# A change to a kernel

A Trainium2 kernel in raw Bass. Each change is traced through the code before it is run; then its result is given, and at the end why.

## The inputs

From the reference program:

~~~python
D_MODEL = 1024
BATCH = 1
SEQ = 256
DEPTH = 2
GRID_W = 64
CTX_LEN = 256
CHUNK = 64
SHORT_CONV = 3
GLA_HEADS = 4
GLA_DK = 128
GLA_DV = 256
GLA_GATE_RANK = 16
GLA_GATE_TAU = 16.0
SSD_HEADS = 16
SSD_HEADDIM = 64
SSD_STATE = 128
SSD_GROUPS = 2
DT_MIN = 0.001
DT_MAX = 0.1
CONF_CH = D_MODEL
CONF_KERNEL = 31
GDN_HEADS = 8
GDN_DK = 128
GDN_DV = 128
N_EXPERTS = 16
EC_CAPACITY = 2
EXPERT_FF = D_MODEL
GLA_QK = GLA_HEADS * GLA_DK
GLA_V = GLA_HEADS * GLA_DV
SSD_INNER = SSD_HEADS * SSD_HEADDIM
SSD_BC = SSD_GROUPS * SSD_STATE
GDN_QK = GDN_HEADS * GDN_DK
GDN_V = GDN_HEADS * GDN_DV
AB_SPLITS = (GLA_QK, GLA_QK, GLA_V, GLA_V, 2 * GLA_GATE_RANK, SSD_INNER, SSD_INNER, SSD_BC, SSD_BC, 2 * SSD_HEADS)
IN_AB = 2 * GLA_QK + 2 * GLA_V + 2 * GLA_GATE_RANK + 2 * SSD_INNER + 2 * SSD_BC + 2 * SSD_HEADS
AB_MIX = GLA_V + SSD_INNER
CD_SPLITS = (CONF_CH, CONF_CH, GDN_QK, GDN_QK, GDN_V, GDN_V, 2 * GDN_HEADS, 2 * GDN_HEADS)
CD_MIX = CONF_CH + GDN_V
~~~

The reference program's inputs, by name, type and shape:

~~~text
x: float32 [1, 256, 1024]
c: float32 [1, 1024]
ctx: float32 [1, 256, 1024]
c_ctx: float32 [1024]
mod_w: float32 [2, 1024, 6144]
mod_b: float32 [2, 6144]
norm1_g: float32 [2, 1024]
norm2_g: float32 [2, 1024]
ab_w_in: float32 [1, 1024, 5696]
ab_b_in: float32 [1, 5696]
ab_w_out: float32 [1, 2048, 1024]
ab_b_out: float32 [1, 1024]
gla_w_gate2: float32 [1, 2, 16, 512]
gla_b_gate2: float32 [1, 2, 512]
gla_norm_g: float32 [1, 1024]
ssd_conv_w: float32 [1, 3, 1536]
ssd_conv_b: float32 [1, 1536]
ssd_dt_bias: float32 [1, 2, 16]
ssd_a_log: float32 [1, 2, 16]
ssd_d: float32 [1, 16]
ssd_norm_g: float32 [1, 1024]
cd_w_in: float32 [1, 1024, 6176]
cd_b_in: float32 [1, 6176]
cd_w_out: float32 [1, 2048, 1024]
cd_b_out: float32 [1, 1024]
conf_dw_w: float32 [1, 31, 1024]
conf_dw_b: float32 [1, 1024]
conf_ln_g: float32 [1, 1024]
conf_ln_b: float32 [1, 1024]
gdn_conv_w: float32 [1, 3, 3072]
gdn_a_log: float32 [1, 2, 8]
gdn_dt_bias: float32 [1, 2, 8]
gdn_norm_g: float32 [1, 1024]
moe_router: float32 [2, 1024, 16]
moe_w1: float32 [2, 16, 1024, 1024]
moe_w3: float32 [2, 16, 1024, 1024]
moe_w2: float32 [2, 16, 1024, 1024]
final_norm_g: float32 [1024]
~~~

## The kernel

This version passes the check below. Parts that the changes do not touch are left out, as marked.

~~~python
from contextlib import ExitStack
import concourse.bass as bass
from concourse import mybir
ALU = mybir.AluOpType
ACT = mybir.ActivationFunctionType
F32 = mybir.dt.float32
I32 = mybir.dt.int32
BF16 = mybir.dt.bfloat16
AX = mybir.AxisListType
P = 128
D = 1024
KD = D // P
SEQ = 256
T = 2 * SEQ
NT = T // P
# ... lines 16 to 69 left out
def weight_groups():
# ... lines 71 to 74 left out
    scale, half = mod(0, 1), mod(0, 2)
# ... lines 76 to 95 left out
        for n, (stage, i, dmas) in enumerate(self.groups):
# ... lines 97 to 101 left out
def hybrid_backbone(nc, A, out):
    rg = Ring()
    assert tuple(rg.place[rg.first[f"moe{layer}"]] % RING for layer in range(2)) == MOE_SLOT
    with ExitStack() as ctx:
        def sem(name):
            return ctx.enter_context(nc.semaphore(name))
        def sb(name, shape, dt=F32, stack=ctx):
            return stack.enter_context(nc.sbuf_tensor(name, shape, dt))
        bank01 = ctx.enter_context(nc.psum_tensor("bank01", [P, 2, 512], F32))
        bank23 = ctx.enter_context(nc.psum_tensor("bank23", [P, 2, 512], F32))
        ps = [bank01[:, 0, :], bank01[:, 1, :], bank23[:, 0, :], bank23[:, 1, :]] \
# ... lines 113 to 115 left out
        hT = sb("hT", [P, KD, T])
        cols = sb("cols", [P, NCOLS])
        modT = sb("modT", [P, 2, 12, 4, 2])
# ... lines 119 to 126 stand in the diff
        rstd = sb("rstd", [P, T])
        iota1 = sb("iota1", [P, CAP])
# ... lines 129 to 137 left out
        with ExitStack() as st:
# ... lines 139 to 161 left out
            with ExitStack() as s2:
                zmix = sb("zmix", [P, 8, T], F32, s2)
                xs_t = sb("xs_t", [P, 8, NT, P], F32, s2)
                bmc = sb("bmc", [P, 2, T], F32, s2)
                cmc = sb("cmc", [P, 2, T], F32, s2)
# ... lines 167 to 170 left out
                row1 = sb("row1", [P, T], F32, s2)
                sqb = sb("sqb", [P, T], F32, s2)
# ... lines 173 to 179 stand in the diff
                ws = [hT[:, 4, :], hT[:, 5, :]]
                states = [[s_in[:, 0, :], s_in[:, 1, :]], [s_in[:, 2, :], small[:, :]]]
                squared = [sqb[:, :], hT[:, 4, :], hT[:, 5, :], mrow[:, :]]
# ... lines 183 to 257 left out
        consts_in = sem("consts_in")
        consts_made = sem("consts_made")
        S = {}
        def sg(name):
# ... lines 262 to 267 stand in the diff
                eng.drain().then_inc(sg(name), 1)
        def slot(n):
# ... lines 270 to 273 left out
        def load_experts(sp, first, layer):
            last = 12 * Q - 1
            order = [(gi, q) for gi in range(12 * Q) for q in range(4) if (gi, q) not in SPARE[layer] + EARLY]
            def part(gi, c0, n):
                return A["moe_w"][layer, gi, :, c0:c0 + n]
# ... lines 279 to 281 left out
            def free(gi, q):
                g, k = order[order.index((gi, q)) - 4 * RING]
                if k == 3:
                    sp.wait_ge(w_used, first + g + 1)
# ... lines 286 to 292 stand in the diff
                sp.wait_ge(sg("htok_turned"), 2 * NT)
                sp.dma_start(hT[:, :, :].rearrange("p k t -> p (k t)"), part(RING, 0, 4096)).then_inc(spare_in, 16)
            else:
# ... lines 296 to 303 left out
                sp.dma_start(hT[:, :, 0:SEQ], part(RING, 0, 2048).rearrange("p (k t) -> p k t", t=SEQ)).then_inc(spare_in, 16)
# ... lines 305 to 312 left out
                sp.dma_start(hT[:, :, SEQ:T], part(RING, 2048, 2048).rearrange("p (k t) -> p k t", t=SEQ)).then_inc(spare_in, 16)
# ... lines 314 to 322 left out
        def load_group(sp, n, stage, i):
            s, got = rg.place[n] % RING, landed[n % RING]
            if stage.startswith("mod"):
                layer, r = int(stage[3]), int(stage[4])
                sp.dma_start(ring[:, s, :, :].rearrange("p g n -> p (g n)"), A["mod_w"][layer, r, i]).then_inc(got, 16)
            elif stage in ("gla", "ssd", "cd"):
                w = A["cd_w"] if stage == "cd" else A["ab_w"]
                base, count = {"gla": (0, 25), "ssd": (25, 20), "cd": (0, 49)}[stage]
                m = 1 if stage == "gla" and i == 0 else min(8, count - i)
                sp.dma_start(ring[:, s, :, :].rearrange("p a (b n) -> p (a b) n", b=2)[:, 0:m, :],
                             w[base + i:base + i + m].rearrange("c p n -> p c n")).then_inc(got, 16)
# ... lines 334 to 437 left out
        def norm_tokens(cw, g):
            n = cw // 4
            return slice(T - cw + n * g, T - cw + n * g + n)
# ... lines 441 to 444 left out
                eng.wait_ge(sg("h_ready"), (KD + NORM_ACT * (i - 1) if i else 0) + k + 1)
        def out_scaled_at(layer, c):
# ... lines 447 to 452 stand in the diff
            sp.dma_start(x[:, :, :], A["xT"].rearrange("(k p) t -> p k t", p=P)).then_inc(consts_in, 16)
            for n, (stage, i, dmas) in enumerate(rg.groups):
                if stage in ("moe0", "moe1"):
# ... lines 456 to 469 stand in the diff
            def group_in(n):
                pe.wait_ge(landed[n % RING], rg.landed[n])
            def keep_warm(n, bank):
                for _ in range(n):
                    mm(ps[bank][:, 0:P], ident[:, :], ident[:, :], start=True, stop=True, skip_group_check=True)
            def modulation_rows(layer, r, halves=(0, 1)):
# ... lines 476 to 479 left out
                for kh in halves:
# ... lines 481 to 485 left out
                    for k in range(4):
                        for g in range(4):
                            last = mm(ps[6][32 * g:32 * g + 32, :], act_c[:, 4 * kh + k, :], w[:, g, k, :],
                                      start=(kh == 0 and k == 0), stop=(kh == 1 and k == 3),
                                      tile_position=(0, 32 * g))
# ... lines 491 to 495 left out
            def modulation_turn(layer, r):
# ... lines 497 to 499 left out
                if layer or r:
                    pe.wait_ge(sg("mod_added"), 3 * layer + r)
# ... lines 502 to 539 left out
            def gla_gate(n):
                h, d = n // 2, n % 2
                if n == 0:
                    pe.wait_ge(consts_in, 80)
# ... lines 544 to 659 left out
            def gla():
                def turn_and_match(n, d):
# ... lines 662 to 664 left out
                    for t in range(NT):
                        tt = slice(t * P, (t + 1) * P)
                        last = mm(ps[1][:, tt], K0[d][:, tt], QG[n % 3][:, tt], start=True, stop=True, skip_group_check=True)
                    last.then_inc(sg("gla_att"), 1)
                def direction(h, d, more):
# ... lines 670 to 672 left out
                    for c in range(NC):
                        b = 64 * (c % 2)
                        last = mm(gla_kv_at(c), kdt[b:b + 64, c // 2, :],
                                  g_v[b:b + 64, bass.ds(2 * h, 2), c // 2, :], start=True, stop=True, skip_group_check=True,
                                  tile_position=(b, 0))
# ... lines 678 to 687 left out
                    for c in range(NC):
# ... lines 689 to 691 left out
                        last = mm(ps[6 + c // 4][b:b + 64, 256 * (c // 2 % 2):256 * (c // 2 % 2) + 256],
                                  QG[n % 3][:, 64 * c:64 * c + 64], sS[:, c, :], start=False, stop=True, skip_group_check=True,
                                  tile_position=(0, b))
# ... lines 695 to 704 left out
                for h in range(GH):
# ... lines 706 to 710 left out
                    for e in range(2):
                        for t in range(NT):
                            src = (g_q if t < 2 else g_k)[:, h, (t % 2) * 256 + e * P:(t % 2) * 256 + e * P + P]
                            last = nc.tensor.transpose(ps[2 * (h % 2) + e][:, t * P:(t + 1) * P], src, ident[:, :])
                    last.then_inc(sg("head_turned"), 1)
            def ssd_gates():
                pe.wait_ge(sg("turn_copied"), counts_ssd)
                pe.wait_ge(sg("conv_silu"), 12)
# ... lines 719 to 726 stand in the diff
                    nc.tensor.transpose(ps[0][:, t * P:(t + 1) * P], dtc[:, t * P:(t + 1) * P], ident[:, :])
                    nc.tensor.transpose(ps[1][:, t * P:(t + 1) * P], ac[:, t * P:(t + 1) * P], ident[:, :])
# ... lines 729 to 752 stand in the diff
                    if v:
                        pe.wait_ge(sg("ssd_ws"), v)
                    mm(ps[6], bm_t[:, g, ssd_order(d, i), :], wv[v % 2], start=True, stop=True).then_inc(sg("kv"), 1)
                def item_inter(v):
                    g, d, i = SSD_ITEMS[v]
                    pe.wait_ge(sg("ssd_state"), v + 1)
                    mm(ps[6], cmc[:, g, tiles[ssd_order(d, i + 1)]], states[d][i % 2], start=True, stop=True).then_inc(sg("ssd_inter"), 1)
                def item_add(v):
# ... lines 761 to 764 left out
                    for c in range(4):
                        last = mm(ps[c][:, tiles[ssd_order(d, i + 1)]], ws[v % 2][:, c * P:(c + 1) * P], ident[:, :],
                                  start=(v % 6 == 0), stop=True, skip_group_check=True)
                    last.then_inc(sg("ssd_acc"), 1)
                def outputs(k, q):
# ... lines 770 to 773 left out
                    if k == 4 and q == 0:
                        pe.wait_ge(sg("ssd_skip"), 2)
# ... lines 776 to 797 stand in the diff
                        item_add(SSD_ACC[z])
                    outputs(k, q)
                    if z - 1 in SSD_KV:
# ... lines 801 to 806 stand in the diff
                pe.wait_ge(sg("gate_cums"), 2)
                pe.wait_ge(sg("mod_added"), 5)
                for t in range(NT):
                    nc.tensor.transpose(ps[7][:, t * P:(t + 1) * P], gcb[:, t * P:(t + 1) * P], ident[:, :])
                mm(ps[6][:, 0:256], ones[:, :], albuf2, start=True, stop=True).then_inc(sg("gate_cums_turned"), 1)
            def gdn():
                tiles = [slice(t * P, (t + 1) * P) for t in range(NT)]
                half = [slice(0, 64), slice(64, 128)]
# ... lines 815 to 817 left out
                def level_r(p, l):
# ... lines 819 to 825 left out
                    for d in range(2):
                        for t in range(NT):
                            if l < 6:
                                for hf in ((0, 1), (1, 0))[d]:
                                    r = half[hf]
                                    last = mm(U4[r, d ^ hf, t, :], S[r, d, t, r], H[r, d ^ hf, t, :], start=True, stop=True,
                                              skip_group_check=True, tile_position=(64 * hf, 64 * hf))
                            else:
                                to, of = half[d], half[1 - d]
                                last = mm(U4[to, d, t, :], S[of, d, t, to], H[of, 1, t, :], start=True, stop=True,
                                          skip_group_check=True, tile_position=(64 - 64 * d, 64 * d))
                    last.then_inc(sg("gdn_R"), 1)
                def level_p(p, l):
# ... lines 839 to 846 left out
                    for d in range(2):
                        for t in range(NT):
                            if l < 6:
                                for hf in ((0, 1), (1, 0))[d]:
                                    r, v = half[hf], d ^ hf
                                    last = mm(P4[r, v, t, :], H[r, v, t, :], Rs[r, v, t, :], start=True, stop=True,
                                              skip_group_check=True, tile_position=(64 * hf, 64 * hf))
                            else:
                                r = half[d]
                                last = mm(P4[r, d, t, :], H[r, 0, t, :], Rs[r, d, t, :], start=True, stop=True,
                                          skip_group_check=True, tile_position=(64 * d, 64 * d))
# ... lines 858 to 975 left out
                def fill(it, n):
# ... lines 977 to 1062 left out
            def out_projection_ab():
                def product(v, n):
                    bank, half, k0, right, start = {1: (0, 0, 0, [mixA[:, k, 0:SEQ] for k in range(8)], True),
# ... lines 1066 to 1116 left out
            def route(layer, streams):
                tiles = [t for t in range(NT) if t // 2 in streams]
# ... lines 1119 to 1140 left out
                nc.tensor.transpose(ps[3][:, 0:P], lgT, ident[:, :]).then_inc(sg("logits_turned"), 1)
# ... lines 1142 to 1156 left out
            def experts(layer, streams):
                first = rg.first[f"moe{layer}"]
                def gather(q, b):
                    if q >= Q or b >= 2 * len(streams):
                        return
                    half, s = b // len(streams), streams[b % len(streams)]
# ... lines 1163 to 1191 left out
                def product(q, gi, kh, lhs, banks, ks=range(4)):
# ... lines 1193 to 1198 left out
                    for k in ks:
# ... lines 1200 to 1208 left out
                        for s in streams:
                            for j in range(4):
                                last = mm(ps[banks + s][32 * j:32 * j + 32, :], lhs[s][:, 4 * kh + k, 32 * j:32 * j + 32],
                                          piece(g, k, j), start=(kh == 0 and k == 0), stop=(kh == 1 and k == 3),
                                          tile_position=(0, 32 * j))
# ... lines 1214 to 1234 left out
                def turn_gates(u):
                    if u >= 2 * len(streams):
                        return
                    s, half = streams[u // 2], u % 2
# ... lines 1239 to 1338 left out
        def _(act):
# ... lines 1340 to 1348 left out
            def norm(i, layer, which, cw):
                if i == 0:
                    act.wait_ge(consts_in, 48)
                    for k in range(KD // 2):
                        A_(hT[:, k, T - cw:T], x[:, k, T - cw:T], ACT.Square).then_inc(sg("norm_squared"), 1)
# ... lines 1354 to 1362 left out
                for k in range(NORM_ACT if i else KD):
                    act.wait_ge(sg("norm_scaled"), 8 * i + k + 1)
                    for s in range(2):
# ... lines 1366 to 1368 left out
                        last = A_(hT[:, k, cc], hT[:, k, cc], ACT.Identity, bias=mod(layer, 3 * which, k, s),
                                  scale=afac[:, layer, which, k, s:s + 1])
                    last.then_inc(sg("h_ready"), 1)
            def gla_exps(n):
# ... lines 1373 to 1379 left out
                A_(K1[d], K1[d], ACT.Exp, scale=1.0 / 16).then_inc(sg("gla_exps"), 1)
            def gla_logits(n):
                h, d = n // 2, n % 2
                act.wait_ge(sg("gla_gz"), n + 1)
                A_(gz, ps[6 + n % 2][:, :], ACT.Identity, bias=col("gla_bg", 4 * d + h)).then_inc(sg("gla_z"), 1)
            def gla_softplus(n):
# ... lines 1386 to 1390 left out
                A_(gl, gu, ACT.Ln, bias=1.0).then_inc(sg("gla_lnz"), 1)
# ... lines 1392 to 1397 left out
            def finish_conv(p, dest, conv_bias):
# ... lines 1399 to 1401 left out
                A_(to, conv_sum(p)[:, p["c0"]:T], ACT.Silu, bias=conv_bias(p)).then_inc(sg("conv_silu"), 1)
# ... lines 1403 to 1414 left out
            def project_gla(dest):
                p = PLAN["gla"][0]
                act.wait_ge(sg("proj_done"), 1)
                A_(dest(p), ps[0][:, :], ACT.Identity, bias=p["bias"]).then_inc(sg("proj_evacuated"), 1)
# ... lines 1419 to 1450 left out
            def project(made, dest, conv_bias=None, between=None):
                waiting = None
                for j, p in enumerate(made):
                    bank, c0 = ps[p["no"] % 4], p["c0"]
                    act.wait_ge(sg("proj_done"), p["no"] + 1 - 4 * len(PAIRS))
                    if p["how"] == "conv":
# ... lines 1457 to 1462 left out
                        A_(conv_pad(p)[:, s0:2, 1:SEQ + 1], bank[:, c0:T].rearrange("p (s t) -> p s t", t=SEQ), ACT.Identity,
                           bias=p["bias"]).then_inc(sg("proj_evacuated"), 1)
                        act.drain().then_inc(sg("conv_in"), 1)
                    elif p["how"] in ("gate", "glu"):
# ... lines 1467 to 1469 left out
                        A_(gsig[i % 2] if p["how"] == "gate" else gval[i % 2], bank[:, SEQ:T],
                           ACT.Sigmoid if p["how"] == "gate" else ACT.Identity, bias=p["bias"]).then_inc(sg("proj_evacuated"), 1)
                        if p["how"] == "glu":
                            act.drain().then_inc(sg("glu_in"), 1)
                    else:
                        A_(dest(p), bank[:, c0:T], ACT.Silu if p["how"] == "silu" else ACT.Identity,
                           bias=p["bias"]).then_inc(sg("proj_evacuated"), 1)
# ... lines 1477 to 1485 left out
            def gate_softplus(j):
# ... lines 1487 to 1490 left out
                if j == 30:
# ... lines 1492 to 1494 left out
                    A_(ekd, ekd, ACT.Exp).then_inc(sg("gate_exps"), 1)
# ... lines 1496 to 1505 left out
                if j == 6:
                    act.wait_ge(sg("sp_abs"), 2)
                    A_(alogx[0:64, :], cols[0:64, COL_AT["gdn_alog"]:COL_AT["gdn_alog"] + 1], ACT.Exp)
                    A_(g_u[0:64, :], g_u[0:64, :], ACT.Exp, scale=-1.0).then_inc(sg("sp_u"), 1)
# ... lines 1510 to 1512 left out
            def gdn():
# ... lines 1514 to 1534 left out
                def decay(n, d):
# ... lines 1536 to 1543 left out
                    A_(e, e, ACT.Exp, scale=-1.0).then_inc(sg("gdn_E"), 1)
# ... lines 1545 to 1608 left out
                for k in range(KD):
                    act.wait_ge(sg("conf_scaled"), k + 1)
                    A_(conf[:, k, :], conf[:, k, :], ACT.Silu, bias=col("conf_bb", k), scale=col("conf_g", k)).then_inc(sg("conf_done"), 1)
# ... lines 1612 to 1629 left out
            def route(layer, streams):
                n = 2 * len(streams)
                for m in range(2 * n):
# ... lines 1633 to 1635 left out
                    if m == 1:
                        act.wait_ge(sg("logits_shifted"), layer + 1)
                        A_(aff[:, NT - n:NT, :], aff[:, NT - n:NT, :], ACT.Exp).then_inc(sg("aff_exp"), 1)
            def experts(layer, streams):
                def gather(q, b):
                    if q >= Q or b >= 2 * len(streams):
                        return
                    half, s = b // len(streams), streams[b % len(streams)]
# ... lines 1644 to 1681 left out
                for dt in range(KD):
                    act.wait_ge(sg("moe_added"), 8 * (Q * layer + Q - 1) + dt + 1)
                    A_(hT[:, dt, cc], x[:, dt, cc], ACT.Square).then_inc(sg("norm_squared"), 1)
            def ssd_softplus(j):
                if j == 6:
                    act.wait_ge(sg("sp_abs"), 1)
                    A_(alog_e[64:128, :], cols[64:128, COL_AT["ssd_alog"]:COL_AT["ssd_alog"] + 1], ACT.Exp)
                    A_(sp_u[64:128, :], sp_u[64:128, :], ACT.Exp, scale=-1.0).then_inc(sg("sp_u"), 1)
# ... lines 1690 to 1692 left out
            def ssd_gates():
                act.wait_ge(sg("gate_gap"), 1)
                A_(albuf[:, :, :], albuf[:, :, :], ACT.Ln)
                A_(eal[:, :, :], ps[2][:, 0:256].rearrange("p (t r) -> p t r", t=NT), ACT.Exp)
                A_(cdec[:, :, :], acT[:, :, :], ACT.Exp)
# ... lines 1698 to 1713 stand in the diff
                    if c >= 4:
                        act.wait_ge(sg("ssd_sums"), c - 3)
                    A_(squared[c % 4], zmix[:, c, :], ACT.Square).then_inc(sg("ssd_squares"), 1)
# ... lines 1717 to 1758 left out
            def dest(p):
# ... lines 1760 to 1765 left out
                return {"q": g_q, "k": g_k, "r": mixA, "z": zmix, "bm": bmc, "cm": cmc}[p["kind"]][:, p["i"], :]
            def ssd_conv_bias(p):
                return col("ssd_cb", {"xs": 0, "bm": 8, "cm": 10}[p["kind"]] + p["i"])
            act.dma_start(dsk[:, :], A["ssd_d"].broadcast_to([P, SH])).then_inc(consts_in, 16)
            act.wait_ge(consts_in, 48)
# ... lines 1771 to 1773 left out
            act.dma_start(w2p[:, :, :], A["w2p"]).then_inc(consts_in, 16)
            act.dma_start(vbias[:, :, :].rearrange("p e c -> p (e c)"), A["gla_bv"].broadcast_to([P, 8 * P])).then_inc(consts_in, 16)
# ... lines 1776 to 1778 left out
            act.dma_start(router[:, :, :], A["router"][0]).then_inc(sg("router_in"), 16)
            act.wait_ge(sg("conv_pads"), 1)
            project_ssd(dest, ssd_conv_bias)
# ... lines 1782 to 1788 stand in the diff
            route(0, (0, 1))
            experts(0, (0, 1))
# ... lines 1791 to 1794 left out
            act.dma_start(router[:, :, :], A["router"][1]).then_inc(sg("router_in"), 16)
# ... lines 1796 to 1803 left out
        def _(dve):
            V = nc.vector
            def modulation(layer, r):
                dve.wait_ge(sg("mod_turned"), 3 * layer + r + 1)
                src = ps[7][:, :].rearrange("p (q g s) -> p g q s", q=4, g=4)[:, :, :, 0:2]
                bias = col(f"mod_b{layer}", 16 * r, 16).rearrange("p (g q) -> p g q", g=4).unsqueeze(3).broadcast_to([P, 4, 4, 2])
                V.tensor_tensor(modT[:, layer, 4 * r:4 * r + 4, :, :], src, bias, ALU.add)
                dve.drain().then_inc(sg("mod_added"), 1)
# ... lines 1812 to 1816 left out
            def squares(cw):
                for k in range(KD // 2, KD):
                    xk = x[:, k, T - cw:T]
                    V.tensor_tensor(hT[:, k, T - cw:T], xk, xk, ALU.mult).then_inc(sg("norm_squares2"), 1)
# ... lines 1821 to 1827 left out
            def norm(i, cw):
# ... lines 1829 to 1832 left out
                for k in range(KD):
                    V.tensor_tensor(hT[:, k, c0:T], x[:, k, c0:T], norm_bank(i)[:, 0:cw], ALU.mult).then_inc(sg("norm_scaled"), 1)
# ... lines 1835 to 1887 left out
            def pair_sum(u, n, dest):
# ... lines 1889 to 1894 left out
                V.scalar_tensor_tensor(to, pair_banks(u)[bank], p["bias"], src, ALU.add, ALU.add).then_inc(sg("pair_out"), 1)
# ... lines 1896 to 1982 left out
            def gate_softplus(j):
# ... lines 1984 to 1986 left out
                if j == 25:
                    dve.wait_ge(sg("gate_cums_turned"), 2)
# ... lines 1989 to 2017 left out
                if j == 20:
# ... lines 2019 to 2025 left out
                    last.then_inc(sg("gate_cums"), 1)
# ... lines 2027 to 2038 left out
            def gdn():
                tiles = [slice(t * P, (t + 1) * P) for t in range(NT)]
                half = [slice(0, 64), slice(64, 128)]
                def order(i, d):
                    return (1, 0, 3, 2)[i] if d else i
                def keys(n):
# ... lines 2045 to 2050 left out
                    V.tensor_tensor(k_t[:, n, :, :], k_t[:, n, :, :],
                                    skT[:, :, 0, n:n + 1].broadcast_to([P, NT, P]), ALU.mult).then_inc(sg("gdn_Kt"), 1)
# ... lines 2053 to 2057 left out
                def level(p, l):
# ... lines 2059 to 2062 left out
                    for mask, to, name in ((hmask, Hb[(l + 1) % 3], "gdn_H"), (fmask, Fb[p % 2], "gdn_F")):
                        V.copy_predicated(to, mask[:, l, :].unsqueeze(1).unsqueeze(1).broadcast_to([P, 2, NT, 64]), P4).then_inc(sg(name), 1)
# ... lines 2065 to 2080 left out
                def near(n, d):
# ... lines 2082 to 2190 left out
                for g in range(4):
                    og2 = q_t[:, 2 * g:2 * g + 2, :, :]
                    V.tensor_tensor(og2, og2, onr[:, 2 * g:2 * g + 2, :].unsqueeze(3).broadcast_to([P, 2, 2, P]), ALU.mult).then_inc(sg("head_normed"), 1)
# ... lines 2194 to 2205 left out
            def out_projection_ab():
                def mix(to, a, b):
                    return V.tensor_tensor(to, a, b, ALU.subtract)
                lat, ctx_ = slice(SEQ, T), slice(0, SEQ)
                dve.drain()
                dve.wait_ge(sg("weights_mixed"), out_mixed(0, 0))
                t1 = [v[:, :, :].rearrange("p a (b t) -> p (a b) t", t=SEQ) for v in (bmc, cmc)]
                t2 = bm_t[:, :, :, :].rearrange("p a (b t) c -> p (a b) (t c)", b=2)
                mix(t2, zmix[:, 0:4, lat], t1[0])
                for j, v in enumerate((s_in[:, 2, :], row1[:, :])):
                    mix(v.rearrange("p (a t) -> p a t", t=SEQ), zmix[:, 4 + 2 * j:6 + 2 * j, lat], t1[1][:, 2 * j:2 * j + 2, :])
                dve.drain().then_inc(sg("pair_out"), 1)
                for k in range(8):
                    mix(mixed_out[4][k], zmix[:, k, ctx_], mixed_out[2][k])
# ... lines 2220 to 2226 stand in the diff
                        y = s_in[:, n // 2, SEQ * (n % 2):SEQ * (n % 2) + SEQ]
                        dve.wait_ge(sg("prod_done"), out_product(v, product))
# ... lines 2229 to 2233 left out
                        last = V.tensor_tensor(hT[:, c, cc], x[:, c, cc], x[:, c, cc], ALU.mult)
# ... lines 2235 to 2237 left out
            def out_projection(layer, streams, bias):
                for s in streams:
                    for h in range(2):
                        last = V.tensor_tensor(gbias[:, 4 * h:4 * h + 4, s], modT[:, layer, 4 + h, :, s], col(bias, 4 * h, 4), ALU.mult)
                last.then_inc(sg("out_bias"), 1)
                for c in range(8):
# ... lines 2244 to 2247 left out
                    V.tensor_tensor(hT[:, c, cc], x[:, c, cc], x[:, c, cc], ALU.mult).then_inc(sg("norm_squared"), 1)
                dve.drain().then_inc(sg("x_ready"), 1)
            def route(layer, streams):
# ... lines 2251 to 2305 left out
                for i, s in enumerate(streams):
                    for half in range(2):
                        dve.wait_ge(sg("gates_turned"), 4 * layer + 2 * i + half + 1)
                        V.tensor_copy(gateT[:, s, 2 * half:2 * half + 2, :], ps[5 + half][:, :].rearrange("p (q t) -> p q t", q=2)).then_inc(sg("gates_copied"), 1)
# ... lines 2310 to 2350 left out
            def ssd_step():
# ... lines 2352 to 2355 left out
                V.memset(ac[:, :], 0.0)
# ... lines 2357 to 2359 left out
            def ssd_softplus():
                rows = slice(64, 128)
# ... lines 2362 to 2364 left out
                V.tensor_tensor_scan(ac[64:96, :], rst128[64:96, :], sp_w[64:96, :], 0.0, ALU.mult, ALU.add)
                V.tensor_tensor_scan(ac[96:128, ::-1], rst128[96:128, :], sp_w[96:128, ::-1], 0.0, ALU.mult, ALU.add)
            def ssd_sums():
                dve.drain()
                for t in range(NT):
                    for d in range(2):
                        e = t * P + edge(d)
# ... lines 2372 to 2386 stand in the diff
                modulation(0, 2)
            def ssd():
# ... lines 2389 to 2401 stand in the diff
                    if v >= 4:
                        dve.wait_ge(sg("ssd_inter"), v - 3)
# ... lines 2404 to 2411 left out
                def item_scale(v):
                    g, d, i = SSD_ITEMS[v]
                    if v >= 2:
                        dve.wait_ge(sg("ssd_acc"), v - 1)
                    dve.wait_ge(sg("ssd_inter"), v + 1)
# ... lines 2417 to 2423 stand in the diff
                    V.tensor_scalar(rstd[:, :], ps[6 - 2 * g], 1.0 / 512, 1e-6, ALU.mult, ALU.add).then_inc(sg("root_in"), 1)
                def scale(g):
# ... lines 2426 to 2431 left out
                for z in range(-4, 33):
                    k, q = z // 4, z % 4
                    for c in SSD_EVAC.get(z, []):
# ... lines 2435 to 2442 stand in the diff
                scale(0)
                mean(1)
                scale(1)
            def gla():
                def direction(n):
# ... lines 2448 to 2450 left out
                    V.copy_predicated(attm[:, d, :, :], m_gla[:, d:d + 1, :].broadcast_to([P, NT, P]),
# ... lines 2452 to 2493 left out
            dve.wait_ge(consts_in, 48)
# ... lines 2495 to 2520 left out
        def _(pool):
            G = nc.gpsimd
# ... lines 2523 to 2530 stand in the diff
            G.iota(iota1[:, :], [[1, CAP]], base=1, channel_multiplier=0, allow_small_or_imprecise_dtypes=True)
            pool.drain()
            G.memset(rst64[:, :].rearrange("p (c j) -> p c j", j=CH)[:, :, 0:1], 0.0)
# ... lines 2534 to 2544 stand in the diff
            pool.drain()
# ... lines 2546 to 2560 left out
            def mix_h():
                c, l = slice(0, SEQ), slice(SEQ, T)
                t1, t2, t4, t3 = [t_ssd[4 * n:4 * n + 4] for n in range(4)]
                pool.wait_ge(sg("gla_o"), 2 * GH)
                for to, a, b in ((t1, [hT[:, k, l] for k in range(4)], [hT[:, k, c] for k in range(4)]),
                                 (t2, [hT[:, 4 + k, l] for k in range(4)], t1), (t4, [hT[:, 4 + k, c] for k in range(4)], t2),
                                 (t3, [hT[:, 4 + k, l] for k in range(4)], [hT[:, k, l] for k in range(4)])):
# ... lines 2568 to 2570 left out
            def mix_out():
                for v, n in OUT_MIX:
# ... lines 2573 to 2579 stand in the diff
                            last = G.tensor_tensor(to[:, :, :].rearrange("p a (b t) -> p (a b) t", t=SEQ), m[:, :, SEQ:T], m[:, :, 0:SEQ], ALU.subtract)
                    elif n == 1:
                        pool.wait_ge(landed[(rg.first["about"] + v // 2) % RING], rg.landed[rg.first["about"] + v // 2])
                        last = G.tensor_tensor(a21, a21, a22, ALU.add)
                    elif n == 2:
# ... lines 2585 to 2587 left out
                    elif n == 4:
# ... lines 2589 to 2595 left out
            def gla_values():
                pool.wait_ge(consts_in, 80)
# ... lines 2598 to 2603 left out
            def ssd():
                def skip_blocks(g):
                    G.tensor_tensor(dskI[:, 8 * g:8 * g + 8, :], ident[:, :].unsqueeze(1).broadcast_to([P, 8, P]),
                                    dsk[:, 8 * g:8 * g + 8].unsqueeze(2).broadcast_to([P, 8, P]), ALU.mult).then_inc(sg("ssd_skip"), 1)
                pool.wait_ge(sg("gate_gap"), 1)
                pool.wait_ge(sg("ssd_weights"), 1)
# ... lines 2610 to 2621 left out
            def gdn_masks():
                at = gts[:, :, :, :, :].rearrange("p i t d h -> p (i t d h)")
                blk, near, prev, m = at[:, 0:P], at[:, P:P + 64], at[:, P + 64:P + 128], at[:, P + 128:P + 192]
                G.memset(emask[:, :, :], 1.0)
                pool.drain()
                for d in range(2):
                    sign = 1 - 2 * d
                    G.affine_select(out=emask[:, d, :], in_=emask[:, d, :], compare_op=ALU.is_ge, fill=0.0, base=0,
                                    pattern=[[sign, P]], channel_multiplier=-sign)
# ... lines 2631 to 2666 left out
            def gdn():
# ... lines 2668 to 2694 left out
                def masked_decay(n):
# ... lines 2696 to 2700 left out
                    G.tensor_tensor(aqk[n % 3].rearrange("p (d t c) -> p d t c", d=2, t=2), ES[n % 2][:, :, 2:4, :],
                                    emask[:, :, :].unsqueeze(2).broadcast_to([P, 2, 2, P]), ALU.mult).then_inc(sg("gdn_EM"), 1)
                def decayed_queries(n):
# ... lines 2704 to 2707 left out
                    G.tensor_tensor(q, q, qc.unsqueeze(1).broadcast_to([P, 2, SEQ]), ALU.mult).then_inc(sg("gdn_qcs"), 1)
# ... lines 2709 to 2740 left out
def pack_columns(np, a):
# ... lines 2742 to 2745 left out
    def tiles(vec, order, place):
        for j, (kind, i) in enumerate(order):
# ... lines 2748 to 2792 left out
    for j, (kind, i) in enumerate(order):
# ... lines 2794 to 2804 left out
    for gi, (name, half, kh) in enumerate(MOE_ORDER):
# ... lines 2806 to 2843 left out
~~~

## The check

Each version is built for the chip and then run in the instruction-level simulator with its race detector on. The run must end, and the outputs must be finite and agree with the reference within bounds. A version can fail by a data race, a semaphore race, a deadlock, NaN or inf, wrong values, a read of memory that it has not written, or a refusal by the build. The simulator fills memory that was never written with NaN and refuses most reads of bytes that still belong to an earlier tile.

## Change 1, to the kernel above

~~~diff
--- before.py
+++ after.py
@@ -119,8 +119,7 @@
         afac = sb("afac", [P, 2, 2, KD, 2])
         ident = sb("ident", [P, P])
         ones = sb("ones", [P, P])
-        m_far = sb("m_far", [P, 2, P], BF16)
-        identb = sb("identb", [P, P], BF16)
+        past = sb("past", [P, 2, P])
         rst64 = sb("rst64", [P, T])
         rst128 = sb("rst128", [P, T])
         small = sb("small", [P, T])
@@ -173,7 +172,7 @@
                 dtT, acT, dtw, cdec, eal, albuf, nacT = [sb(f"ssd_g{i}", [P, NT, 64], F32, s2) for i in range(7)]
                 alog_e = sb("alog_e", [P, 1], F32, s2)
                 dtc, ac, sp_w, sp_l, sp_z, sp_u = [x[:, i, :] for i in range(6)]
-                cbs = [x[:, 6, :], x[:, 7, :]]
+                cbs = [[x[:, 6, :], x[:, 7, :]], [bmc[:, 0, :], bmc[:, 1, :]]]
                 mats = [x[:, i, :] for i in (0, 2, 3, 4, 5)] + [row1[:, :], hT[:, 6, :], hT[:, 7, :]]
                 dskI = hT[:, 0:4, :].rearrange("p a (b c) -> p (a b) c", c=P)
                 wv = [mrow[:, :], rstd[:, :]]
@@ -262,6 +261,7 @@
             if name not in S:
                 S[name] = sem(name)
             return S[name]
+        ssd_rows = nc.dram_tensor("ssd_rows", (64, T), F32, kind="Internal").ap()
         block = ctx.enter_context(nc.Block())
         def prime(eng, name):
             for _ in range(2):
@@ -286,7 +286,7 @@
                 else:
                     sp.wait_ge(sg("quarter_used"), 36 * Q * layer + 3 * g + k + 1)
             if layer == 0:
-                sp.wait_ge(sg("ssd_y"), 8)
+                sp.wait_ge(sg("ssd_y"), 16)
                 sp.dma_start(early[:, :], part(last, 0, 4096)).then_inc(early_in, 16)
                 for gi in range(RING):
                     whole(gi)
@@ -447,6 +447,17 @@
             return (k_t[:, c % 2, :, :].rearrange("p t c -> p (t c)") if layer else s_in[:, c % 2, :])
         def gathered(layer, streams, q, b):
             return 16 * layer + 2 * len(streams) * q + b
+        def rows_out(sp):
+            sp.wait_ge(sg("gate_cums"), 1)
+            sp.dma_start(ssd_rows, ac[64:128, :]).then_inc(sg("dram_written"), 16)
+            sp.wait_ge(sg("dram_written"), 16)
+            sp.wait_ge(sg("gate_cums_turned"), 1)
+        def decay_rows(sp, k, d):
+            if k >= 2:
+                sp.wait_ge(sg("ssd_y"), 2 * k - 3 + d)
+            for hp in range(2):
+                r = 32 * d + 2 * k + hp
+                sp.dma_start(mats[(4 * k + 2 * d + hp) % 8], ssd_rows[r:r + 1, :].broadcast_to([P, T])).then_inc(sg(f"ssd_row{2 * (k % 2) + d}"), 16)
         @block.sync
         def _(sp):
             sp.dma_start(cols[:, :], A["cols"]).then_inc(consts_in, 16)
@@ -456,14 +467,23 @@
                     if i == 0:
                         load_experts(sp, n, int(stage[3]))
                     continue
+                if (stage, i) == ("about", 4):
+                    rows_out(sp)
+                    for k in range(2):
+                        for d in range(2):
+                            decay_rows(sp, k, d)
+                if (stage, i) == ("mod10", 0):
+                    for k in range(2, 8):
+                        for d in range(2):
+                            decay_rows(sp, k, d)
                 if n >= RING:
                     sp.wait_ge(w_used, n - RING + 1)
                 load_group(sp, n, stage, i)
             for half in range(2):
                 sp.wait_ge(sg("out_ready"), half + 1)
                 sp.dma_start(out.rearrange("(k p) t -> p k t", p=P)[:, 4 * half:4 * half + 4, :],
-                             hT[:, 4 * half:4 * half + 4, SEQ:T]).then_inc(sg("out_written"), 16)
-            sp.wait_ge(sg("out_written"), 32)
+                             hT[:, 4 * half:4 * half + 4, SEQ:T]).then_inc(sg("dram_written"), 16)
+            sp.wait_ge(sg("dram_written"), 48)
         @block.tensor
         def _(pe):
             mm = nc.tensor.matmul
@@ -719,8 +739,7 @@
                 for g in range(2):
                     for t in range(NT):
                         tt = slice(t * P, (t + 1) * P)
-                        last = mm(ps[4 + g][:, tt], bmc[:, g, tt], cmc[:, g, tt], start=True, stop=True, skip_group_check=True)
-                    last.then_inc(sg("ssd_cb"), 1)
+                        mm(ps[4 + g][:, tt], bmc[:, g, tt], cmc[:, g, tt], start=True, stop=True, skip_group_check=True)
                 pe.wait_ge(sg("gate_cums"), 1)
                 pe.wait_ge(sg("pair_out"), summed(4 * len(PAIRS)))
                 for t in range(NT):
@@ -729,24 +748,6 @@
                 mm(ps[2][:, 0:256], ones[:, :], albuf[:, :, :], start=True, stop=True).then_inc(sg("gate_cums_turned"), 1)
             def ssd():
                 tiles = [slice(t * P, (t + 1) * P) for t in range(NT)]
-                def spreads(k, hp):
-                    if k >= 8:
-                        return
-                    if k == 0 and hp == 0:
-                        pe.wait_ge(sg("ssd_weights"), 1)
-                    for d in range(2):
-                        u = 4 * k + 2 * hp + d
-                        if u >= 3:
-                            pe.wait_ge(sg("ssd_decay"), u - 2)
-                        elif u == 2:
-                            pe.wait_ge(sg("mod_added"), 3)
-                        r = slice(64 + 32 * d, 96 + 32 * d)
-                        mm(ps[(4, 5, 7)[u % 3]], ident[r, 64 + 32 * d + 2 * k + hp:65 + 32 * d + 2 * k + hp].broadcast_to([32, P]), ac[r, :],
-                           start=True, stop=False, tile_position=(64 + 32 * d, 0))
-                    for d in range(2):
-                        u = 4 * k + 2 * hp + d
-                        mm(ps[(4, 5, 7)[u % 3]].rearrange("p (t i) -> p t i", t=NT), identb[:, :], m_far[:, d:d + 1, :].broadcast_to([P, NT, P]),
-                           start=False, stop=True).then_inc(sg("ssd_bc"), 1)
                 def item_kv(v):
                     g, d, i = SSD_ITEMS[v]
                     pe.wait_ge(sg("ssd_wv"), v + 1)
@@ -776,22 +777,21 @@
                     for n in range(3 * q, 3 * q + 3):
                         kind, t = n // 4, n % 4
                         if kind and t == 0:
-                            pe.wait_ge(sg("ssd_mat"), 4 * k + 2 + kind)
+                            pe.wait_ge(sg("ssd_mat"), 4 * k + 2 * kind)
                         for hp in range(2):
                             half = slice(64 * hp, 64 * hp + 64)
-                            right = mats[(4 * k + 2 * hp + kind - 1) % 8][:, tiles[t]] if kind else dskI[:, 2 * k + hp, :]
+                            right = mats[(4 * k + 2 * kind - 2 + hp) % 8][:, tiles[t]] if kind else dskI[:, 2 * k + hp, :]
                             last = mm(ps[k % 4][half, tiles[t]], xs_t[:, k, t, half], right, start=False, stop=True,
                                       skip_group_check=True, tile_position=(0, 64 * hp))
+                        if n == 7:
+                            last.then_inc(sg("ssd_y"), 1)
                     if q == 3:
                         last.then_inc(sg("ssd_y"), 1)
                 def square_sum(c):
                     pe.wait_ge(sg("ssd_squares"), c + 1)
                     mm(ps[6 if c < 4 else 4], ones[:, :], squared[c % 4], start=(c % 4 == 0), stop=(c % 4 == 3)).then_inc(sg("ssd_sums"), 1)
-                pe.wait_ge(sg("ssd_cbm"), 2)
                 for z in range(-4, 32):
                     k, q = z // 4, z % 4
-                    if q < 2:
-                        spreads(k + 1, q)
                     if z in SSD_KV:
                         item_kv(SSD_KV[z])
                     if z in SSD_ACC:
@@ -801,6 +801,8 @@
                         item_inter(SSD_KV[z - 1])
                     if z >= 28:
                         square_sum(z - 28)
+                pe.wait_ge(sg("ssd_cbm"), 1)
+                pe.wait_ge(sg("mod_added"), 3)
                 for c in range(4, 7):
                     square_sum(c)
             def gdn_gates():
@@ -1698,16 +1700,15 @@
                 A_(dtw[:, :, :], dtw[:, :, :], ACT.Exp).then_inc(sg("gate_exps"), 1)
                 modulation(0, 2)
             def ssd():
+                act.wait_ge(sg("ssd_weights"), 1)
                 for k in range(8):
-                    for hp in range(2):
-                        for d in range(2):
-                            u, r = 4 * k + 2 * hp + d, 32 * d + 2 * k + hp
-                            act.wait_ge(sg("ssd_bc"), u + 1)
-                            if k >= 2:
-                                act.wait_ge(sg("ssd_y"), k - 1)
+                    for d in range(2):
+                        act.wait_ge(sg(f"ssd_row{2 * (k % 2) + d}"), 32 * (k // 2 + 1))
+                        for hp in range(2):
+                            u, r = 4 * k + 2 * d + hp, 32 * d + 2 * k + hp
                             for t in range(NT):
-                                last = A_(mats[u % 8][:, t * P:t * P + P], ps[(4, 5, 7)[u % 3]][:, t * P:t * P + P], ACT.Exp,
-                                          bias=nacT[:, t, r:r + 1])
+                                m = mats[u % 8][:, t * P:t * P + P]
+                                last = A_(m, m, ACT.Exp, bias=nacT[:, t, r:r + 1])
                             last.then_inc(sg("ssd_decay"), 1)
                 def square(c):
                     act.wait_ge(sg("ssd_gated"), c + 1)
@@ -1782,7 +1783,7 @@
             ssd_gates()
             ssd()
             act.wait_ge(sg("head_mixed"), GH + 2)
-            act.dma_start(x[:, :, :], A["xT"].rearrange("(k p) t -> p k t", p=P)).then_inc(sg("x_again"), 16)
+            act.dma_start(x[:, :, :], A["xT"].rearrange("(k p) t -> p k t", p=P)).then_inc(consts_in, 16)
             out_projection_ab()
             norm(1, 0, 1, T)
             modulation(1, 0)
@@ -2220,7 +2221,7 @@
                 dve.drain().then_inc(sg("pair_out"), 1)
                 mix(mixA[:, :, lat], zmix[:, :, lat], mixA[:, :, lat])
                 dve.drain().then_inc(sg("pair_out"), 1)
-                dve.wait_ge(sg("x_again"), 16)
+                dve.wait_ge(consts_in, 96)
                 for v in range(4):
                     for n, (half, s, bank, product, copy) in enumerate(((0, 0, 2, 2, 1), (0, 1, 1, 3, 6), (1, 1, 0, 7, 5), (1, 0, 0, 7, 4))):
                         c, cc = 2 * v + half, slice(SEQ * s, SEQ * s + SEQ)
@@ -2372,15 +2373,17 @@
                         last = V.tensor_scalar(albuf[:, t, 32 * d:32 * d + 32], ident[:, 64 + 32 * d:96 + 32 * d], ac[:, e:e + 1], None, ALU.mult)
                 last.then_inc(sg("gate_cums"), 1)
             def ssd_gates():
-                for g in range(2):
-                    dve.wait_ge(sg("ssd_cb"), g + 1)
-                    V.tensor_copy(cbs[g], ps[4 + g]).then_inc(sg("ssd_cbm"), 1)
                 dve.wait_ge(sg("gate_cums_turned"), 1)
                 V.tensor_copy(dtT[:, :, :], ps[0][:, :].rearrange("p (t r) -> p t r", t=NT)[:, :, 64:128])
                 V.tensor_copy(acT[:, :, :], ps[1][:, :].rearrange("p (t r) -> p t r", t=NT)[:, :, 64:128])
                 V.tensor_scalar(albuf[:, :, :], ps[0][:, :].rearrange("p (t r) -> p t r", t=NT)[:, :, 64:128], TINY, None, ALU.add)
                 dve.drain()
                 V.tensor_tensor(dtw[:, :, :], ps[2][:, 0:256].rearrange("p (t r) -> p t r", t=NT), acT[:, :, :], ALU.subtract).then_inc(sg("gate_gap"), 1)
+                for g in range(2):
+                    for d in range(2):
+                        last = V.tensor_tensor(cbs[g][d].rearrange("p (t i) -> p t i", t=NT), ps[4 + g].rearrange("p (t i) -> p t i", t=NT),
+                                               past[:, d:d + 1, :].broadcast_to([P, NT, P]), ALU.mult)
+                last.then_inc(sg("ssd_cbm"), 1)
                 dve.wait_ge(sg("gate_exps"), 1)
                 V.tensor_tensor(nacT[:, :, :], albuf[:, :, :], acT[:, :, :], ALU.subtract)
                 V.tensor_tensor(dtw[:, :, :], dtw[:, :, :], dtT[:, :, :], ALU.mult).then_inc(sg("ssd_weights"), 1)
@@ -2389,13 +2392,13 @@
                 def over(v, g, d, t):
                     r0 = 32 * d + 8 * g
                     return v[:, t, r0:r0 + 8].rearrange("p (c a) -> p c a", a=2).unsqueeze(3).broadcast_to([P, 4, 2, 64])
-                def matrices(k, hp):
+                def matrices(k, d):
                     if k >= 8:
                         return
-                    for d in range(2):
-                        u = 4 * k + 2 * hp + d
+                    for hp in range(2):
+                        u = 4 * k + 2 * d + hp
                         dve.wait_ge(sg("ssd_decay"), u + 1)
-                        V.tensor_tensor(mats[u % 8], mats[u % 8], cbs[k // 4], ALU.mult).then_inc(sg("ssd_mat"), 1)
+                        V.scalar_tensor_tensor(mats[u % 8], mats[u % 8], 3e38, cbs[k // 4][d], ALU.min, ALU.mult).then_inc(sg("ssd_mat"), 1)
                 def item_state(v):
                     g, d, i = SSD_ITEMS[v]
                     new, old = states[d][i % 2], states[d][1 - i % 2]
@@ -2417,7 +2420,7 @@
                     V.tensor_tensor(heads(ws[v % 2]), heads(ps[6]), over(cdec, g, d, ssd_order(d, i + 1)), ALU.mult).then_inc(sg("ssd_ws"), 1)
                 def gate(c):
                     dve.wait_ge(sg("ssd_acc"), 6 * (c // 4 + 1))
-                    dve.wait_ge(sg("ssd_y"), c + 1)
+                    dve.wait_ge(sg("ssd_y"), 2 * c + 2)
                     V.tensor_tensor(zmix[:, c, :], zmix[:, c, :], ps[c % 4], ALU.mult).then_inc(sg("ssd_gated"), 1)
                 def mean(g):
                     dve.wait_ge(sg("ssd_sums"), 4 * g + 4)
@@ -2435,8 +2438,8 @@
                         gate(c)
                     if z in SSD_KV:
                         item_state(SSD_KV[z])
-                    if q in (1, 2):
-                        matrices(k + 1, q - 1)
+                    if q in (2, 3):
+                        matrices(k + 1, q - 2)
                     if z - 1 in SSD_KV:
                         item_scale(SSD_KV[z - 1])
                 mean(0)
@@ -2523,8 +2526,7 @@
             G.memset(act_c[:, :, :], 0.0)
             G.memset(ident[:, :], 0.0)
             G.memset(ones[:, :], 1.0)
-            G.memset(identb[:, :], 0.0)
-            G.memset(m_far[:, :, :], 0.0)
+            G.memset(past[:, :, :], 1.0)
             G.memset(m_gla[:, :, :], 1)
             G.memset(rst64[:, :], 1.0)
             G.memset(rst128[:, :], 1.0)
@@ -2534,11 +2536,9 @@
             G.memset(rst128[:, :].rearrange("p (c j) -> p c j", j=P)[:, :, 0:1], 0.0)
             G.affine_select(out=ident[:, :], in_=ident[:, :], compare_op=ALU.not_equal, fill=1.0, base=0,
                             pattern=[[-1, P]], channel_multiplier=1)
-            G.affine_select(out=identb[:, :], in_=identb[:, :], compare_op=ALU.not_equal, fill=1.0, base=0,
-                            pattern=[[-1, P]], channel_multiplier=1)
             for d in range(2):
                 sign = 1 - 2 * d
-                G.affine_select(out=m_far[:, d, :], in_=m_far[:, d, :], compare_op=ALU.is_ge, fill=-1e30, base=0,
+                G.affine_select(out=past[:, d, :], in_=past[:, d, :], compare_op=ALU.is_ge, fill=0.0, base=0,
                                 pattern=[[sign, P]], channel_multiplier=-sign)
                 G.affine_select(out=m_gla[:, d, :], in_=m_gla[:, d, :], compare_op=ALU.is_ge, fill=0, base=0,
                                 pattern=[[sign, P]], channel_multiplier=-sign)
@@ -2573,7 +2573,7 @@
                     wa, wb = out_weights(2 * v), out_weights(2 * v + 1)
                     a11, a12, a21, a22 = wa[:, 0:8, :], wa[:, 8:16, :], wb[:, 0:8, :], wb[:, 8:16, :]
                     if n == 0:
-                        pool.wait_ge(sg("ssd_y"), 8)
+                        pool.wait_ge(sg("ssd_y"), 16)
                         pool.wait_ge(sg("ssd_gated"), 8)
                         for i, to in enumerate((bmc, cmc)):
                             m = mixA[:, 4 * i:4 * i + 4, :]
~~~

### Trace

1. Hunks in order.
- Allocation: `m_far` and `identb` (512 + 256 B per partition) become `past`, F32 [P,2,P], 1024 B.
- `cbs` becomes [g][d]: x rows 6 and 7, and the two `bmc` rows.
- DRAM `ssd_rows` (64, T).
- Expert load: `ssd_y` 8 becomes 16.
- SP: `rows_out` and `decay_rows`, hooked at ("about", 4) and ("mod10", 0). `out_written` becomes `dram_written`, final wait 48.
- PE: `ssd_cb` and `spreads` (banks 4, 5, 7) go. `outputs` gets new `mats` indices, a new `ssd_mat` wait and an extra `ssd_y`. The waits on `ssd_cbm` and `mod_added` move to the end.
- ACT: in-place Exp on `mats` after `ssd_row0..3`.
- `x_again` becomes `consts_in` 96.
- DVE: masked `cbs`, `matrices(k, d)` with min then mult, `gate` waits 2c+2.
- Pool: `past` made, `mix_out` waits `ssd_y` 16.

2. Space and semaphores. SBUF grows by 256 B. Semaphores lost: `ssd_cb`, `ssd_bc`, `out_written`, `x_again`. Gained: `dram_written` and four `ssd_row`. The net is +1 against the 256 that the Trainium skill's overview gives. Neither total can be formed from the printed lines.

3. Is the DRAM row buffer written before it is read? `ssd_sums` drains after the scans that fill `ac`, then increments `gate_cums` on its last op. SP waits `gate_cums` 1, copies `ac[64:128, :]`, and waits `dram_written` 16 before any row read. The Trainium skill's DMA page requires a wait on the full increment for a DMA that reads another's output; it is there. Row r = 32d+2k+hp is `ac` partition 64+r, the row that the old `ident` column chose. Closed.

4. Do the first row DMAs overwrite live data? For k=0 the slots are 0..3: x rows 0, 2, 3, 4. For k=1 they are 4..7: x row 5, `row1`, hT 6 and 7. x row 0 is `dtc`, which PE transposes into bank 0 before `gate_cums_turned`, and `rows_out` waits for that. MATMULs complete in order, so the bank-2 matmul's increment covers the transposes. `sp_w` is read by scans before the DVE drain. hT 6 and 7 are read by `mix_h` and the projections; PE waits `pair_out` for all pairs before the transposes, so those products are finished. x row 1, `ac` itself, is not in `mats`. Earlier users of `row1` are in left-out lines. The printed accesses are ordered.

5. Slot reuse. k=2, d=0 takes slots 0 and 1 and waits `ssd_y` 1, the n==7 increment of k=0, after kind 1 has read slots 0 and 1 at all four t. k=2, d=1 waits 2, the q==3 increment of k=0. k=7, d=1 takes slots 6 and 7 and waits 2·7−3+1 = 12, the end of k=5, whose d=1 slots are (20+2+hp)%8 = 6, 7. n==7 occurs only in q=2 (n = 6, 7, 8), once per k. The total is 16, matching both waits of 16; `gate(c)` waits 2c+2. Closed.

6. Can different increments meet an `ssd_row` wait? Semaphore 2(k%2)+d gets two DMAs per use, +32. ACT waits 32 for k=0 and 1, 64 for k=2 and 3, 128 for k=6 and 7. The next pair on a semaphore is issued after `ssd_y`, which follows PE's read, DVE's product and ACT's earlier wait. The two DMAs in flight are both required. Closed.

7. Indices across engines. SP, ACT, DVE and PE all use u = 4k+2d+hp. PE kind 1 reads 4k+hp after `ssd_mat` 4k+2; kind 2 reads 4k+2+hp after 4k+4. At k=7 that is 32, the last of DVE's 32 increments. ACT's bias column r agrees with SP's row. Closed.

8. Does a cycle arise? DVE makes `matrices(0, 0)` at z=-2 and `(0, 1)` at z=-1; PE first needs them at z=1 and z=2. In block k, DVE's `matrices(k+1, 1)` needs `ssd_y` 2k, the end of PE's block k-1, which uses matrices made in block k-2. No backward edge. On SP, the first hook needs only `gate_cums_turned`, which needs the earlier projections. The second hook's last wait is 12, met inside PE's `ssd`. That loop takes its inputs from DVE, ACT and Pool. `weight_groups` is left out; `landed[(rg.first["about"] + v // 2) % RING]` with v up to 3 fits two "about" groups of four chunks, so i is 0 and 4, and `kh` fits mod i = 0, 1. Nothing printed makes a cycle.

9. `bmc` as `cbs[1]`. The CB matmuls read `bmc` before the transposes on PE, and DVE writes after `gate_cums_turned`. PE passed `turn_copied` before this, so `bm_t` is built; `item_kv` reads `bm_t` and `item_inter` reads `cmc`. `mix_out` overwrites `bmc` after `ssd_gated` 8, and DVE's gate(7) follows its last `matrices`. Closed.

10. Same-engine hazard on DVE: the `cbs` writes now follow the drain in `ssd_gates`. They are read in `ssd()`, and between them `modulation(0, 2)` has a `dve.drain()`. Closed there.

11. PSUM. Banks 4 and 5 are read by DVE for `cbs`; the next printed write in the SSD loop is `square_sum(4)` to bank 4, after `ssd_cbm` 1, whose single increment is on the last of four ops. Bank 6 is first written by `item_kv` after `ssd_wv`. Bank 7 is protected by `mod_added` 3, retained after the loop. `nacT` was reached through PE's `ssd_weights` wait; ACT now waits for `ssd_weights` itself.

12. Mask and numbers. `past` is 1 where `m_far` was 0, by the same `is_ge` pattern with fill 0.0, after the drain that follows the memset. The Exp is now unmasked: row minus own cumulative sum plus ln dt. On the wrong side of the diagonal it may exceed 88 and give inf. Does inf × 0 give NaN? DVE applies `ALU.min` with 3e38 first, so 3e38 × 0 = 0. The valid side has a nonpositive decay exponent and is untouched by the min. The check as stated demands finite outputs; an intermediate inf remains a residual risk. The operand order matches the existing `scalar_tensor_tensor`, and both SBUF inputs start at partition 0.

13. Counts that move. `consts_in`: cols, x and dsk make 48, w2p and vbias make 80, the reload makes 96. The reload follows `head_mixed` GH+2, long after the waits for 48 and 80. `dram_written` is 16 + 32 = 48. The x reload follows DVE's gates, which follow all reads of `mats` and `cbs`, and ACT has waited for every row DMA. Closed.

14. Weighing. No printed fault is found. The riskiest new access is SP's DMA into `mats`, closed by `sp.wait_ge(sg("gate_cums_turned"), 1)` for the first trips and `sp.wait_ge(sg("ssd_y"), 2 * k - 3 + d)` for the rest. What remains is a transient inf, the unseen group order and unseen users of `row1`. The forecast is a pass.

Verdict before the run: it passes the check (chance of passing: 76 in 100).

### Result

The version produced NaN or inf.

~~~text
NonfiniteError: dt.float32@x_set:[[4096, 128], [1, 128]]_acted has 8124 nonfinite elements, 49.5849609375%
~~~

## Trying a fix

Steps 12 and 14 named it. Pitch 4096 is a row of `x`, which holds `mats`, written by ACT's `ACT.Exp`; 8124 of 128 × 128 results is 49.58%, about the 8128 wrong-side pairs. DVE's `ALU.min` comes too late: a repair must bound the exponent before Exp.

~~~diff
--- before.py
+++ after.py
@@ -1709,6 +1709,9 @@
                             for t in range(NT):
                                 m = mats[u % 8][:, t * P:t * P + P]
-                                last = A_(m, m, ACT.Exp, bias=nacT[:, t, r:r + 1])
-                            last.then_inc(sg("ssd_decay"), 1)
+                                A_(m, m, ACT.Relu, bias=nacT[:, t, r:r + 1], scale=-1.0)
+                        act.drain()
+                        for hp in range(2):
+                            m = mats[(4 * k + 2 * d + hp) % 8]
+                            A_(m, m, ACT.Exp, scale=-1.0).then_inc(sg("ssd_decay"), 1)
                 def square(c):
                     act.wait_ge(sg("ssd_gated"), c + 1)
@@ -2386,5 +2389,5 @@
                 last.then_inc(sg("ssd_cbm"), 1)
                 dve.wait_ge(sg("gate_exps"), 1)
-                V.tensor_tensor(nacT[:, :, :], albuf[:, :, :], acT[:, :, :], ALU.subtract)
+                V.scalar_tensor_tensor(nacT[:, :, :], acT[:, :, :], 16.0, albuf[:, :, :], ALU.add, ALU.subtract)
                 V.tensor_tensor(dtw[:, :, :], dtw[:, :, :], dtT[:, :, :], ALU.mult).then_inc(sg("ssd_weights"), 1)
                 modulation(0, 2)
@@ -2399,5 +2402,5 @@
                         u = 4 * k + 2 * d + hp
                         dve.wait_ge(sg("ssd_decay"), u + 1)
-                        V.scalar_tensor_tensor(mats[u % 8], mats[u % 8], 3e38, cbs[k // 4][d], ALU.min, ALU.mult).then_inc(sg("ssd_mat"), 1)
+                        V.scalar_tensor_tensor(mats[u % 8], mats[u % 8], 8886110.520507872, cbs[k // 4][d], ALU.mult, ALU.mult).then_inc(sg("ssd_mat"), 1)
                 def item_state(v):
                     g, d, i = SSD_ITEMS[v]
~~~

With x the old exponent, ACT now forms Relu(16 - x) and Exp of its negative, so every result is at most 1; DVE restores the factor e^16. Valid entries keep their value while dt stays below e^16. The drain orders Relu before Exp, and `ssd_decay` still counts 32. Risks are one more rounding in `nacT`, a left-out reader of `nacT`, and a later fault that the early stop hid. A pass is more likely than not. Chance of passing: 77 in 100.

The patched version passed the check.

The run confirms the cure: Exp now sees an argument of at most 0, and all outputs pass, though the version was not run on a chip. It gives up the single ACT pass and adds a drain for each pair. "Valid entries keep their value" holds only up to rounding and for entries above the underflow that the factor e^-16 brings nearer. That nothing left out reads `nacT` was a guess.

## Why change 1 failed

The rule comes from the message: the simulator rejects a nonfinite ACT result (`_acted`) at the instruction, not only in outputs. The old kernel added `m_far`, with `fill=-1e30` off the causal side, to the PSUM sum before the Exp, so those elements became 0.

On a chip (not run), inf would become 3e38 and then 0 by the code's arithmetic, if DVE's min treats inf as an ordinary large value, so likely only the checker objects.

The trace in hindsight. Step 12 went wrong. It derived the event, "it may exceed 88 and give inf", then set it aside with "The check as stated demands finite outputs; an intermediate inf remains a residual risk". The check's list of failures names "NaN or inf" without limiting it to outputs.

The code showed the danger: the change deletes the `fill=-1e30` mask ahead of Exp and adds `3e38` with `ALU.min` behind it, a clamp with a use only if Exp overflows. Step 14 then listed "a transient inf" among remainders and named the SP DMA as the riskiest access. The patched version keeps that DMA as it was and passes.

The slot, `ssd_y`, `ssd_row` and `consts_in` counts of steps 5, 6, 7 and 13 hold.

To carry over. When a change moves a mask from before an Exp to a multiply after it, and the Exp's argument can overflow on the masked side, bound that argument; a clamp on the result comes too late where the check rejects inf on the way.
